# A change to a kernel

A Trainium2 kernel in raw Bass. Each change is traced through the code before it is run; then its result is given, and at the end why.

## The inputs

From the reference program:

~~~python
D_MODEL = 1024
BATCH = 1
SEQ = 512
DEPTH = 1
SSM_WIDTH = D_MODEL // 2
SSM_GROUP = 16
SSM_GROUPS = SSM_WIDTH // SSM_GROUP
SSM_STATE = 64
DT_MIN = 1e-3
DT_MAX = 1e-1
MLA_HEADS = 8
MLA_NOPE = 64
MLA_ROPE = 32
MLA_V = 64
MLA_Q_LORA = 384
MLA_KV_LORA = 256
ROPE_THETA = 10000.0
Q_BLOCK = 128
N_BRANCHES = 2
IN_SPLITS = [SSM_WIDTH,
             SSM_WIDTH + MLA_Q_LORA,
             SSM_WIDTH + MLA_Q_LORA + MLA_KV_LORA,
             SSM_WIDTH + MLA_Q_LORA + MLA_KV_LORA + MLA_ROPE]
IN_WIDTH = SSM_WIDTH + MLA_Q_LORA + MLA_KV_LORA + MLA_ROPE + N_BRANCHES * D_MODEL
MEM_TOKENS = 256
MEM_HEADS = 4
MEM_HEAD_DIM = D_MODEL // MEM_HEADS
PEER_HEADS = 8
PEER_N_KEYS = 128
PEER_EXPERTS = PEER_N_KEYS * PEER_N_KEYS
PEER_KEY_DIM = 256
PEER_HALF = PEER_KEY_DIM // 2
PEER_TOPK = 16
PEER_TOKEN_BLOCK = 128
NORM_EPS = 1e-6
kernel_name = "hybrid_s5_mla_peer_encoder"
~~~

The reference program's inputs, by name, type and shape:

~~~text
x: float32 [1, 512, 1024]
mem: float32 [1, 256, 1024]
positions: int32 [1, 512]
g_mix: float32 [1, 1024]
w_in: float32 [1, 1024, 3232]
b_gate: float32 [1, 2048]
ssm_lam_re: float32 [1, 2, 32, 64]
ssm_lam_im: float32 [1, 2, 32, 64]
ssm_log_dt: float32 [1, 2, 32]
ssm_b_re: float32 [1, 2, 32, 64, 16]
ssm_b_im: float32 [1, 2, 32, 64, 16]
ssm_c_re: float32 [1, 2, 32, 16, 64]
ssm_c_im: float32 [1, 2, 32, 16, 64]
ssm_d: float32 [1, 512]
w_ssm_glu: float32 [1, 512, 2048]
g_q_lora: float32 [1, 384]
w_uq: float32 [1, 384, 768]
g_kv_lora: float32 [1, 256]
w_ukv: float32 [1, 256, 1024]
w_mla_o: float32 [1, 512, 1024]
w_out: float32 [1, 1024, 1024]
g_mem_q: float32 [1, 1024]
g_mem_kv: float32 [1, 1024]
w_mem_q: float32 [1, 1024, 1024]
w_mem_kv: float32 [1, 1024, 2048]
w_mem_o: float32 [1, 1024, 1024]
g_peer: float32 [1, 1024]
w_peer_q: float32 [1, 1024, 2048]
peer_sub_keys: float32 [1, 8, 2, 128, 128]
peer_u: float32 [1, 16384, 1024]
peer_v: float32 [1, 16384, 1024]
g_final: float32 [1024]
~~~

## The kernel

This version passes the check below. Parts that the changes do not touch are left out, as marked.

~~~python
import math
from contextlib import ExitStack
import numpy as np
import concourse.bass as bass
import concourse.mybir as mybir
F32 = mybir.dt.float32
F32R = mybir.dt.float32r
I32 = mybir.dt.int32
U32 = mybir.dt.uint32
ALU = mybir.AluOpType
ACT = mybir.ActivationFunctionType
AX = mybir.AxisListType
P = 128
T, D = 512, 1024
NT, KD = T // P, D // P
EPS = 1e-6
SW, G, CG = 512, 32, 16
# ... lines 18 to 20 left out
GB = 8
NB = G // GB
NH, NOPE, ROPE, HV = 8, 64, 32, 64
QL, KVL = 384, 256
QD = NOPE + ROPE
MT, MH, MD = 256, 4, 256
PH, NK, KH, TOPK = 8, 128, 128, 16
NHS = 2 * PH
NG = NT * PH
VEC = {}
# ... lines 31 to 45 left out
SLOTS = 3
TOPK_STEPS = 25
SLAB = 2048
URING, VRING = 12, 12
# ... lines 50 to 64 left out
def psum_jobs():
# ... lines 66 to 98 left out
    def attend(i):
# ... lines 100 to 104 left out
        if i >= 3 and (i - 3) % NT == NT - 1:
            k += [("Om", (i - 3) // NT, d) for d in range(2)]
        return k
    for m in range(KD):
        j.append(("Qm", m))
        if m >= 2:
# ... lines 111 to 120 stand in the diff
    u = []
    for i in range(KD):
        u += [(("gs", i), [("gs", i)], False), (("gm", i), [("gm", i)], False),
              (("glu", i), [("val", i), ("gate", i)], False), (("mla", i), [("mla", i)], False)]
    u += [(("out", n), [("out", n, 0), ("out", n, 1)], True) for n in range(4)]
# ... lines 126 to 132 stand in the diff
         (("c", 0), ("cq", 1)), (("c", 1), ("ckv", 0)), (("c", 2), ("kr",)),
         (("ukv",), ("K", NH - 2))]
    for i in range(KD):
        s.append((("gates", i), ("split", "gm", i)))
        s.append((("mix", i), ("split", "mla", i)))
# ... lines 138 to 144 stand in the diff
    return w[:, lo:hi].rearrange("(k p) n -> p k n", p=P)
def encoder_layer(nc, x, mem, positions, g_mix, w_in, b_gate, ssm_lam_re, ssm_lam_im, ssm_log_dt,
                  ssm_b_re, ssm_b_im, ssm_c_re, ssm_c_im, ssm_d, w_ssm_glu, g_q_lora, w_uq,
                  g_kv_lora, w_ukv, w_mla_o, w_out, g_mem_q, g_mem_kv, w_mem_q, w_mem_kv, w_mem_o,
                  g_peer, w_peer_q, peer_sub_keys, peer_u, peer_v, g_final, consts, out):
    ctx = ExitStack()
    with ctx:
        def sb(name, *shape, dt=F32):
            return ctx.enter_context(nc.sbuf_tensor(name, list(shape), dt))
        def sem(name):
            return ctx.enter_context(nc.semaphore(name))
# ... lines 156 to 162 left out
        H = sb("H", P, NT, D)
# ... lines 164 to 167 left out
        XN, XNr = shared("XN", NT * D, "XNr")
        FTm, FTr = shared("FT", KD * T, "FTr")
        FT = FTm[:, :].rearrange("p (k t) -> p k t", k=KD)
        slabs = sb("slabs", P, SLOTS * SLAB)
        WS, WSr = shared("WS", 2 * SLAB, "WSr")
        R, Rr = shared("R", 28416, "Rr")
        xn = XN[:, :].rearrange("p (t d) -> p t d", t=NT)
        def reg(lo, *shape, base=R, parts=P):
            n = int(np.prod(shape))
            v = base[0:parts, lo:lo + n]
            names = "abcd"[:len(shape)]
            if len(shape) > 1:
                v = v.rearrange(f"p ({' '.join(names)}) -> p {' '.join(names)}",
                                **dict(zip(names, shape)))
            return v
# ... lines 183 to 225 left out
        lat = [reg(21504, T), reg(22016, T)]
        latsq = Hf[:, 0:5 * T].rearrange("p (k t) -> p k t", k=5)
        mixtmp = [[reg(16384 + 512 * (5 * q + i), T) for i in range(5)] for q in range(2)]
        mixTs = [reg(12288, KD, T, base=Rr), reg(4608, KD, T, base=Rr)]
        memx = reg(0, 2, D)
        memTs = [reg(26368, KD, MT, base=Rr), reg(22528, KD, MT, base=Rr)]
# ... lines 232 to 240 stand in the diff
        keysT = reg(20992, NHS, NK)
# ... lines 242 to 248 stand in the diff
        prod = reg(25088, D)
        sc1, cand1 = reg(26112, NK), reg(26368, TOPK * TOPK)
# ... lines 251 to 263 left out
        gate = [reg(27712 + TOPK * i, TOPK) for i in range(2)]
        wgt = [reg(27744 + TOPK * i, TOPK) for i in range(2)]
# ... lines 266 to 272 stand in the diff
        slab_in = [sem(f"slab_in{i}") for i in range(SLOTS)]
        ld_u = [sem(f"ld_u{i}") for i in range(URING)]
        ld_v = [sem(f"ld_v{i}") for i in range(VRING)]
        d_cst, d_vec, d_par, d_ssm = [sem(n) for n in ("d_cst", "d_vec", "d_par", "d_ssm")]
# ... lines 277 to 283 stand in the diff
        args_done, trig_done, table_done = [sem(n) for n in ("args_done", "trig_done", "table_done")]
        vb_done, ext_done, w_done, s_done, yg_done, pow_done = [
            sem(n) for n in ("vb_done", "ext_done", "w_done", "s_done", "yg_done", "pow_done")]
        decay_set, scanned = sem("decay_set"), sem("scanned")
        lat_sq, lat_var, lat_std, lat_done = [sem(n) for n in ("lat_sq", "lat_var", "lat_std", "lat_done")]
        rope_arg, rope_sin, kr_done, qk_done = [sem(n) for n in ("rope_arg", "rope_sin", "kr_done", "qk_done")]
        negmax, p_done = sem("negmax"), sem("p_done")
        mix_done = sem("mix_done")
        x_hi, f_hi, f_lo = sem("x_hi"), sem("f_hi"), sem("f_lo")
        w_hi, w_lo = sem("w_hi"), sem("w_lo")
        mnegmax, mp_done = sem("mnegmax"), sem("mp_done")
        qw_in, q_filled, q_copied, s_filled, s_copied = [
            sem(n) for n in ("qw_in", "q_filled", "q_copied", "s_filled", "s_copied")]
        idx_ready, gates_neg, gates_exp = [sem(n) for n in ("idx_ready", "gates_neg", "gates_exp")]
        dots, gelu_done, w_ready, diag_done, v_summed = [
            sem(n) for n in ("dots", "gelu_done", "w_ready", "diag_done", "v_summed")]
        acc_taken, final_done = sem("acc_taken"), sem("final_done")
        xg_done = sem("xg_done")
# ... lines 302 to 312 left out
        def await_full(eng, key):
            b, n = place[key]
            eng.wait_ge(filled[b], n + 1)
            return ps[b]
        def empty(key):
            return drained[place[key][0]]
        def await_drained(eng, key):
            b, n = place[key]
            eng.wait_ge(drained[b], n + 1)
        plan = slab_plan()
        slab_no = {k: i for i, (k, _) in enumerate(plan)}
        def slab(key, *shape):
            s = (slab_no[key] % SLOTS) * SLAB
            n = int(np.prod(shape))
            return slabs[:, s:s + n].rearrange("p (k n) -> p k n", k=shape[0])
        def slab_parts(key):
# ... lines 329 to 331 left out
            if kind == "c" and key[1] < 2:
                lo = SW + 256 * key[1]
                return [(slab(key, 8, 256), rows(w_in, lo, lo + 256))]
            if kind == "c":
                lo = SW + 512
# ... lines 337 to 339 left out
                for i in range(2):
                    at = 128 + 64 * i
# ... lines 342 to 350 left out
            if kind == "mix":
                lo = P * key[1]
# ... lines 353 to 356 left out
            if kind == "gates":
                lo = SW + QL + KVL + ROPE + 128 * key[1]
# ... lines 359 to 361 left out
            w, lo = {"out": (w_out, 0), "mk": (w_mem_kv, 0), "mv": (w_mem_kv, D), "mq": (w_mem_q, 0),
# ... lines 363 to 369 left out
        def await_slab(pe, key):
            n = slab_no[key]
            pe.wait_ge(slab_in[n % SLOTS], slab_need[n])
        units = split_units()
        unit_no = {k: i for i, (k, _, _) in enumerate(units)}
        def unit(key):
# ... lines 376 to 386 left out
            no = unit_no[key]
            if whole:
                base, at, step = (FTr, WSr)[no % 2], 0, SLAB
            else:
                base, at, step = WSr, SLAB * (no % 2), SLAB // 2
            return src, [base[:, at + step * q:at + step * q + n].rearrange("p (k n) -> p k n", k=src.shape[1])
                         for q in range(2)]
        def unit_slab(key):
            kind, i = key
            return {"glu": ("mix", i), "mla": ("mix", i), "gs": ("gates", i), "gm": ("gates", i),
                    "mq": ("mq", i // 2)}.get(kind, key)
        def await_place(eng, no):
            key, _, whole = units[no]
            if no == 0:
                return
            if key == ("out", 0):
                await_full(eng, ("gm", KD - 1))
            elif whole != units[no - 1][2] or key == ("out", 1):
                await_full(eng, units[no - 1 - (key == ("out", 1))][1][-1])
# ... lines 406 to 414 stand in the diff
        def _(sp):
            sp.dma_start(cst[:, :], consts).then_inc(d_cst, 16)
            for i, w in enumerate((ssm_lam_re, ssm_lam_im)):
                sp.dma_start(parrow[i].rearrange("g (d p) -> g d p", d=2),
                             w[0].rearrange("d g p -> g d p")).then_inc(d_par, 16)
            sp.dma_start(dtrow, ssm_log_dt[0].rearrange("d g -> g d"), allow_slow_non_contiguous=True).then_inc(d_par, 16)
            sp.dma_start(drow[:, 0:CG], ssm_d[0].rearrange("(g c) -> g c", g=G)).then_inc(d_par, 16)
            for t in range(NT):
                sp.dma_start(xn[:, t, :], x[0, P * t:P * t + P, :]).then_inc(d_x[t], 16)
            for name, w in (("g_mix", g_mix), ("g_mem_q", g_mem_q), ("g_mem_kv", g_mem_kv),
                            ("g_peer", g_peer), ("b_gate", b_gate), ("g_q_lora", g_q_lora),
                            ("g_kv_lora", g_kv_lora)):
                lo, n = VEC[name]
                sp.dma_start(vecrow[lo:lo + n, :], w[0].rearrange("(k p) -> k p", p=P)).then_inc(d_vec, 16)
            def load_slab(n):
                key = plan[n][0]
                if n >= SLOTS:
                    last = plan[n - SLOTS][1]
                    if last[0] == "split":
                        sp.wait_ge(w_lo, unit_no[last[1:]] + 1)
                    else:
                        await_full(sp, last)
                for dst, src in slab_parts(key):
                    sp.dma_start(dst, src).then_inc(slab_in[n % SLOTS], 16)
# ... lines 439 to 442 left out
            for q in range(NB):
                await_drained(sp, ("D", q, NB - 1))
                if q:
                    await_full(sp, ("Y", q - 1))
# ... lines 447 to 452 left out
            await_full(sp, ("Y", NB - 1))
            for k in range(3):
                src = w_uq[P * k:P * k + P, :].rearrange("p (h n) -> p h n", h=NH)
                sp.dma_start(wuq[:, k, :, 0:QD], src).then_inc(d_wuq, 16)
                sp.dma_start(wuq[:, k, :, QD:QD + 16], src[:, :, NOPE + 16:QD]).then_inc(d_wuq, 16)
                sp.dma_start(wuq[:, k, :, QD + 16:P], src[:, :, NOPE:NOPE + 16]).then_inc(d_wuq, 16)
            sp.dma_start(posb, positions[0].partition_broadcast(P)).then_inc(d_pos, 16)
            sp.dma_start(H[:, :, :], x[0].rearrange("(t p) d -> p t d", p=P)).then_inc(d_res, 16)
            for n in range(6, len(plan)):
                if plan[n][0] == ("mk", 0):
                    sp.wait_ge(mix_done, KD)
                    sp.dma_start(memx, mem[0].rearrange("(t p) d -> p t d", p=P)).then_inc(d_mem, 16)
                    sp.dma_start(keyraw, peer_sub_keys[0].rearrange("h s n d -> n (h s) d")).then_inc(d_key, 16)
                if plan[n][0] == ("mo", 1):
# ... lines 467 to 482 stand in the diff
            for t in range(NT):
                sp.wait_ge(final_done, t + 1)
                sp.dma_start(out[0, P * t:P * t + P, :], xn[:, t, :]).then_inc(d_out, 16)
            sp.wait_ge(d_out, 16 * NT)
        NORMS = (NT, 2, NT, NT, NT)
        before = [sum(NORMS[:k]) for k in range(6)]
        PARTS = [(0, (0, 1, 2, 3)), (1, (0, 1)), (2, (0, 1)), (2, (2, 3)), (3, (0,)), (3, (1,)), (3, (2, 3))]
# ... lines 490 to 492 left out
        def _(act):
# ... lines 494 to 498 left out
            def copy_out(key, dst, src, scale=1.0):
                act.activation(dst, src, ACT.Copy, scale=scale).then_inc(empty(key), 1)
            def squares(part, src, scratch, kind=None):
                k, tiles = PARTS[part]
# ... lines 503 to 511 left out
                lo, hi = 16 * k + tiles[0], 16 * k + tiles[-1] + 1
                act.activation(stat[:, 8 + lo:8 + hi], stat[:, 4 + lo:4 + hi], ACT.Sqrt).then_inc(std_done, 1)
            def high(key, dst, src, scale=1.0):
                act.activation(dst, src, ACT.Copy, scale=scale).then_inc(x_hi, 1)
            def split(no):
                if no >= len(units):
                    return
                src, (hi, lo) = unit(units[no][0])
                await_slab(act, unit_slab(units[no][0]))
                await_place(act, no)
                act.activation(hi, src, ACT.Copy).then_inc(w_hi, 1)
# ... lines 523 to 680 left out
            for i in range(KD):
# ... lines 682 to 684 left out
                for n, kind in enumerate(("gs", "gm")):
                    b = await_full(act, (kind, i))
                    c = VEC["b_gate"][0] + KD * n + i
                    act.activation(s[1 + n], b[:, :], ACT.Sigmoid,
                                   bias=vec[:, c:c + 1]).then_inc(empty((kind, i)), 1)
                    split(4 * i + 2 + n)
                b = await_full(act, ("gate", i))
                act.activation(s[0], b[:, :], ACT.Sigmoid).then_inc(empty(("gate", i)), 1)
# ... lines 693 to 706 left out
            split(unit_no[("mq", 0)])
            split(unit_no[("mq", 1)])
            for q in range(4):
                b = await_full(act, ("keyT", q))
                copy_out(("keyT", q), keysT[:, 4 * q:4 * q + 4, :].rearrange("p k n -> p (k n)"), b[:, :])
            features("g_mem_q", "hT", hTs[0], T, parts=True)
# ... lines 713 to 726 stand in the diff
                b = await_full(act, ("Qm", m))
                copy_out(("Qm", m), QmT[:, m, :], b[:, :])
                if m + 2 < KD:
                    split(unit_no[("mq", m + 2)])
                if m >= 2:
                    attend(2 * m - 4)
# ... lines 733 to 740 stand in the diff
                    c = VEC["g_peer"][0] + n
                    ins = act.activation(FT[:, n, P * t:P * t + P], b[:, P * n:P * n + P], ACT.Copy, scale=vec[:, c:c + 1])
                ins.then_inc(empty(("p0", t, 0)), 1)
# ... lines 744 to 758 stand in the diff
                    copy_out(("pT", k), FT[:, k, 2 * P:T], b[:, 2 * P:T], scale=vec[:, c:c + 1])
            def queries_out(h, s, first=False):
                act.wait_ge(q_filled, h * 2 + (s + 1))
                if not first:
                    act.wait_ge(s_filled, h * 2 + (s - 1))
                cols = slice(2 * P if first else 0, T)
                act.activation(qhs[s][:, cols], ps[4 + s][:, cols], ACT.Copy).then_inc(q_copied, 1)
            def gate_exponentials(g):
                act.wait_ge(gates_neg, g + 1)
                act.activation(ex, cv, ACT.Exp, bias=nmx, accum_out=esum).then_inc(gates_exp, 1)
            def gelu_of(g):
                act.wait_ge(dots, (g + 1) * TOPK)
                act.activation(gel, act_row, ACT.Gelu_apprx_tanh).then_inc(gelu_done, 1)
            def diagonals(g, t, first=False, slots=range(TOPK)):
                act.wait_ge(w_ready, g + 1)
                for s in slots:
                    if not first:
                        act.wait_ge(v_summed, g * TOPK + (s - DRING + 1))
# ... lines 777 to 783 stand in the diff
                    if not last or t < 2:
                        gate_exponentials(g + 2)
                    if last and t == NT - 1:
                        diagonals(g, t)
# ... lines 788 to 805 stand in the diff
            head(PH - 1, last=True)
            final_root(2)
            final_root(3)
        @block.vector
        def _(dve):
# ... lines 811 to 821 left out
            def low(key, dst, src, hi, scale=None):
                highs[0] += 1
                dve.wait_ge(x_hi, highs[0])
                if scale is None:
                    ins = dve.tensor_tensor(dst, src, hi, ALU.subtract)
                else:
                    ins = dve.scalar_tensor_tensor(dst, src, scale, hi, ALU.mult, ALU.subtract)
                ins.then_inc(empty(key), 1)
# ... lines 830 to 834 left out
            def split(no):
                if no >= len(units):
                    return
                src, (hi, lo) = unit(units[no][0])
                await_slab(dve, unit_slab(units[no][0]))
                await_place(dve, no)
                dve.wait_ge(w_hi, no + 1)
                dve.tensor_tensor(lo, src, hi, ALU.subtract).then_inc(w_lo, 1)
            def normalise(part, src, dst):
                k, tiles = PARTS[part]
                lo, hi = 16 * k + tiles[0], 16 * k + tiles[-1] + 1
# ... lines 846 to 903 left out
            for r in range(2):
                px, py = 34 + 8 * r, 50 + 8 * r
                base = 16 + 9 * r
# ... lines 907 to 957 left out
            def scaled_latents(k):
                first, n, src, name = ((0, 2, ckvT, "g_kv_lora"), (2, 3, cqT, "g_q_lora"))[k]
# ... lines 960 to 1111 left out
            for n in range(4):
                b = await_full(dve, ("Km", n))
                dve.tensor_copy(KmT[:, 2 * n:2 * n + 2, :].rearrange("p m t -> p (m t)"), b[:, :]).then_inc(empty(("Km", n)), 1)
                split(unit_no[("mk", 0)] + n + 2)
            for n in range(4):
                b = await_full(dve, ("Vm", n))
                dve.tensor_copy(Vm[:, :, 256 * n:256 * n + 256],
                                b[:, :].rearrange("p (t n) -> p t n", t=2)).then_inc(empty(("Vm", n)), 1)
                split(unit_no[("mv", 0)] + n + 2)
            low_features("g_mem_q", "hT", hTs, T)
            def attend(i):
# ... lines 1123 to 1126 left out
                if 2 <= i < MH * NT + 2:
                    h, qt = divmod(i - 2, NT)
                    b = await_full(dve, ("PTm", i - 2))
                    if h >= 2:
# ... lines 1131 to 1141 stand in the diff
                if m >= 2:
                    attend(2 * m - 4)
# ... lines 1144 to 1162 stand in the diff
                    c = VEC["g_peer"][0] + 4 + n
                    ins = dve.tensor_scalar(FT[:, 4 + n, P * t:P * t + P], b[:, P * n:P * n + P], vec[:, c:c + 1], None, ALU.mult)
# ... lines 1165 to 1178 stand in the diff
                ins.then_inc(c_loop, 1)
                dve.wait_ge(c_loop, count[0])
# ... lines 1181 to 1186 left out
            def scores(h, first=False):
                for s in range(2):
                    dve.wait_ge(s_filled, h * 2 + (s + 1))
                    t0 = 2 if first else 0
                    lstep(dve.tensor_copy(SC[:, t0:, s, :],
                                          ps[6 + s][:, P * t0:].rearrange("p (t n) -> p t n", n=NK)))
                dve.sem_inc(s_copied, 1)
            def topk(t):
# ... lines 1195 to 1212 left out
                dve.sem_inc(idx_ready, 1)
            def gates_of(g, t):
                dve.wait_ge(gates_exp, g + 1)
                lstep(dve.reciprocal(rinv, esum))
                lstep(dve.tensor_scalar(gate[t % 2], ex, rinv, None, ALU.mult))
            def dot_products(g, t, slots=range(TOPK)):
                for s in slots:
                    i = g * TOPK + s
                    dve.wait_ge(ld_u[i % URING], (i // URING + 1) * 16)
                    dve.tensor_tensor_reduce(prod, Ub[i % URING], xn[:, t, :], 1.0, 0.0, ALU.mult, ALU.add,
                                             act_row[:, s:s + 1]).then_inc(dots, 1)
                    dve.wait_ge(dots, g * TOPK + (s + 1))
            def weights(g, t):
                dve.wait_ge(gelu_done, g + 1)
                lstep(dve.tensor_tensor(wgt[t % 2], gel, gate[t % 2], ALU.mult))
                dve.sem_inc(w_ready, 1)
            def take_sum(g, t):
                dve.wait_ge(v_summed, (g + 1) * TOPK)
                for n in range(2):
                    h = H[:, t, 512 * n:512 * n + 512]
# ... lines 1233 to 1247 stand in the diff
                    if ahead:
                        gates_of(g + 2, t)
            def final_variance(t):
                step(dve.tensor_tensor_reduce(prod, H[:, t, :], H[:, t, :], 1.0, 0.0, ALU.mult, ALU.add, sumsq(4, t)))
                dve.tensor_scalar(stat[:, 68 + t:69 + t], sumsq(4, t), 1.0 / D, EPS, ALU.mult, ALU.add).then_inc(var_done, 1)
            def final_rows(t):
# ... lines 1254 to 1256 left out
                dve.scalar_tensor_tensor(xn[:, t, :], H[:, t, :], c, gfrow, ALU.mult, ALU.mult).then_inc(final_done, 1)
            def early_scores(t):
                b = await_full(dve, ("s0", t))
                lstep(dve.tensor_copy(SC[:, t, :, :], b[:, 0:2 * NK].rearrange("p (s n) -> p s n", s=2)))
# ... lines 1261 to 1289 stand in the diff
            head(PH - 1, last=True)
            for t in range(NT - 1):
# ... lines 1292 to 1300 left out
        def _(pe):
            def turn(key, pieces):
                b = take(pe, key)
                for dst, src in pieces(b):
                    n = src.shape[0]
                    last = pe.transpose(dst, src, ident[0:n, 0:n])
                last.then_inc(full(key), 1)
            def product(key, groups, ready=None):
                b = take(pe, key)
                for m, (dst, terms) in enumerate(groups(b)):
                    for n, (lhs, rhs) in enumerate(terms):
                        if ready and m == 0 and n * KD % len(terms) == 0:
                            ready(n * KD // len(terms))
                        last = pe.matmul(dst, lhs, rhs, start=(n == 0), stop=(n == len(terms) - 1))
                last.then_inc(full(key), 1)
            def columns(t):
                return slice(P * t, P * t + P)
            def three(lhs, rhs):
                def terms(ks, by_tile=False):
                    pairs = ((0, 0), (1, 0), (0, 1))
                    order = [(k, q) for k in range(ks) for q in pairs] if by_tile else [(k, q) for q in pairs for k in range(ks)]
                    return [(lhs(a, k), rhs(b, k)) for k, (a, b) in order]
                return terms
# ... lines 1324 to 1463 left out
            for n in range(4):
                pe.wait_ge(w_lo, unit_no[("out", n)] + 1)
                w = unit(("out", n))[1]
                for p in range(2):
                    first = (n, p) == (0, 0)
# ... lines 1469 to 1501 left out
            def attend(i):
                h, qt = divmod(i, NT)
                if i < MH * NT:
                    if qt == 0:
                        await_drained(pe, ("Qm", 2 * h))
                        await_drained(pe, ("Qm", 2 * h + 1))
# ... lines 1508 to 1522 left out
            for m in range(KD):
                memory_query(m)
                if m >= 2:
                    attend(2 * m - 4)
# ... lines 1527 to 1543 stand in the diff
                    turn(("p0", t, half), lambda b: [(b[:, columns(n)], xn[:, t, columns(4 * half + n)]) for n in range(4)])
            def early_query(t):
                product(("q0", t), lambda b: [
                    (b[:, columns(s)], [(qw[:, k, columns(s)], FT[:, k, columns(t)]) for k in range(KD)])
                    for s in range(2)], lambda k: await_drained(pe, ("p0", t, k // 4)))
# ... lines 1549 to 1568 stand in the diff
            for k in range(KD):
                await_drained(pe, ("pT", k))
            def queries(h, s, first=False):
                if s == 0 and not first:
                    pe.wait_ge(qw_in, h * 16)
                cols = slice(2 * P if first else 0, T)
                for k in range(KD):
                    ins = pe.matmul(ps[4 + s][:, cols], qw[:, k, columns(s)], FT[:, k, cols],
                                    start=(k == 0), stop=(k == KD - 1))
                ins.then_inc(q_filled, 1)
            def scores(h, s, first=False):
                pe.wait_ge(q_copied, h * 2 + (s + 1))
                if not first:
                    pe.wait_ge(s_copied, h)
                for t in range(2 if first else 0, NT):
# ... lines 1584 to 1590 stand in the diff
                    i = g * TOPK + s
                    pe.wait_ge(ld_v[i % VRING], (i // VRING + 1) * 16)
                    pe.wait_ge(diag_done, g * TOPK + (s + 1))
                    for n in range(2):
# ... lines 1595 to 1608 stand in the diff
            queries(0, 1, first=True)
            scores(0, 0, first=True)
            scores(0, 1, first=True)
            head(0, first=True)
# ... lines 1613 to 1616 left out
        def _(pool):
# ... lines 1618 to 1670 left out
            def output_matrices(q):
                for half in range(2):
                    lo = GB * q + NB * half
# ... lines 1674 to 1688 left out
            output_matrices(0)
            table_level(5)
# ... lines 1691 to 1704 stand in the diff
            def u_row(g, t, s):
                i = g * TOPK + s
                if i >= URING:
                    pool.wait_ge(dots, i - (URING - 1))
                gather(Ub[i % URING], peer_u, idx[t], s, ld_u[i % URING])
            def v_row(g, t, s):
                i = g * TOPK + s
                if i >= VRING:
# ... lines 1713 to 1719 stand in the diff
                        pool.wait_ge(idx_ready, g + 2)
# ... lines 1721 to 1734 stand in the diff
                head(h)
            head(PH - 1, last=True)
# ... lines 1737 to 1756 left out
~~~

## The check

Each version is built for the chip and then run in the instruction-level simulator with its race detector on. The run must end, and the outputs must be finite and agree with the reference within bounds. A version can fail by a data race, a semaphore race, a deadlock, NaN or inf, wrong values, a read of memory that it has not written, or a refusal by the build. The simulator fills memory that was never written with NaN and refuses most reads of bytes that still belong to an earlier tile.

## Change 1, to the kernel above

~~~diff
--- before.py
+++ after.py
@@ -111,10 +111,11 @@
             j += attend(2 * m - 4) + attend(2 * m - 3)
     for i in range(2 * KD - 4, MH * NT + 3):
         j += attend(i)
-    j += [("mo", n) for n in range(4)]
-    j += [("late", 0, 2), ("p0", 0, 0), ("p0", 0, 1), ("late", 0, 3), ("q0", 0), ("s0", 0)]
-    j += [("p0", 1, 0), ("p0", 1, 1), ("late", 1, 2), ("q0", 1), ("s0", 1)]
-    j += [("late", 1, 3)] + [("late", n, t) for n in (2, 3) for t in (2, 3)]
+    j += [("mo", 0, n) for n in range(4)]
+    j += [("mo", 1, 0), ("p0", 0, 0), ("p0", 0, 1), ("mo", 1, 1), ("q0", 0), ("s0", 0)]
+    j += [("mo", 1, 2), ("mo", 1, 3), ("mo", 2, 0), ("mo", 3, 0)]
+    j += [("p0", 1, 0), ("p0", 1, 1), ("mo", 2, 1), ("q0", 1), ("s0", 1)]
+    j += [("mo", 3, 1)] + [("mo", t, n) for n in (2, 3) for t in (2, 3)]
     j += [("pT", k) for k in range(KD)]
     return j
 def split_units():
@@ -126,7 +127,6 @@
     u += [(("mk", n), [("Km", n)], True) for n in range(4)]
     u += [(("mv", n), [("Vm", n)], True) for n in range(4)]
     u += [(("mq", m), [("Qm", m)], False) for m in range(KD)]
-    u += [(("mo", n), [("mo", n)], True) for n in range(4)]
     return u
 def slab_plan():
     s = [(("u", 0), ("u", 3)), (("u", 1), ("u", 3)),
@@ -138,7 +138,7 @@
     for kind in ("out", "mk", "mv"):
         s += [((kind, n), ("split", kind, n)) for n in range(4)]
     s += [(("mq", n), ("split", "mq", 2 * n + 1)) for n in range(4)]
-    s += [(("mo", n), ("split", "mo", n)) for n in range(4)]
+    s += [(("mo", n), ("mo", 3, n)) for n in range(2)]
     s.append((("pq", 0), ("pT", KD - 1)))
     return s
 def rows(w, lo, hi):
@@ -232,9 +232,9 @@
         KmT, Vm = reg(2048, KD, MT), reg(9728, 2, D)
         hTs = [FTs[1], reg(4608, KD, T, base=Rr)]
         QmT = reg(12288, KD, T)
-        OmTs = [reg(24320, KD, 2 * P, base=Rr), reg(26368, KD, 2 * P, base=Rr)]
-        OmF = [reg(8704, 4, 2 * P), reg(19456, 4, 2 * P)]
-        late_w = [XN[:, 2048:4096].rearrange("p (k n) -> p k n", k=KD), reg(4608, KD, 256), reg(6656, KD, 256)]
+        OmT01 = reg(24064, 2, KD, P)
+        OmT = [OmT01[:, 0], OmT01[:, 1], reg(8704, KD, P), reg(19456, KD, P)]
+        mo_late = [XN[:, 2048:4096].rearrange("p (k n) -> p k n", k=KD), reg(4608, KD, 256)]
         Pmm = [reg(16384, MT), reg(16640, MT)]
         PTm = [reg(16896, 2, T), reg(17920, 2, T)]
         keyraw = reg(18944, NHS, KH)
@@ -242,7 +242,7 @@
         qhs = [reg(0, T), reg(512, T)]
         qh2 = reg(0, 2, T)
         SC = reg(1024, NT, 2, NK)
-        Vb = [reg(3072 + D * i, D) for i in range(VRING)]
+        Vb = [reg(at, D) for at in (10240, 11264, 12288, 13312, 14336, 3072, 7168, 4096, 5120, 6144, 8192, 9216)]
         diag = [reg((19456 if i < 8 else 1024) + P * i, P) for i in range(DRING)]
         gprow = reg(23040, D)
         gfrow = reg(24064, D)
@@ -266,7 +266,7 @@
         act_row = reg(27776, TOPK)
         gel = reg(27792, TOPK)
         junk = reg(17408, D)
-        junk2 = reg(19456, D)
+        junk1, junk2 = reg(24064, D), reg(19456, D)
         ps = [ctx.enter_context(nc.psum_tensor(f"bank{i}", [P, 512], F32)) for i in range(8)]
         filled = [sem(f"filled{i}") for i in range(8)]
         drained = [sem(f"drained{i}") for i in range(8)]
@@ -277,7 +277,7 @@
         d_x = [sem(f"d_x{t}") for t in range(NT)]
         d_res, d_wuq, d_pos, d_mem, d_key = [sem(n) for n in ("d_res", "d_wuq", "d_pos", "d_mem", "d_key")]
         d_grow, d_frow, d_out, d_within = sem("d_grow"), sem("d_frow"), sem("d_out"), sem("d_within")
-        d_late = [sem(f"d_late{i}") for i in range(3)]
+        d_late = [sem(f"d_late{i}") for i in range(2)]
         c_dve, c_act, c_pool, c_loop = [sem(n) for n in ("c_dve", "c_act", "c_pool", "c_loop")]
         sq_done, var_done, std_done, xn_done = [sem(n) for n in ("sq_done", "var_done", "std_done", "xn_done")]
         ones_set, zeros_set, par_rows = [sem(n) for n in ("ones_set", "zeros_set", "par_rows")]
@@ -406,9 +406,10 @@
             elif no >= 2:
                 await_full(eng, units[no - 2][1][-1])
         qw = slab(("pq", 0), 8, 256)
-        Ub = [slabs[:, D * i:D * i + D] for i in range(2 * SLOTS)
-              if i // 2 != slab_no[("pq", 0)] % SLOTS] + [WS[:, D * i:D * i + D] for i in range(4)] + \
-            [reg(3072 + D * i, D) for i in range(VRING, 16)]
+        Ub = [WS[:, D * i:D * i + D] for i in range(4)] + [reg(15360 + D * i, D) for i in range(4)]
+        for n in range(2):
+            at = SLAB * (slab_no[("mo", n)] % SLOTS)
+            Ub += [slabs[:, at + D * i:at + D * i + D] for i in range(2)]
         assert len(Ub) == URING
         block = ctx.enter_context(nc.Block())
         @block.sync
@@ -467,16 +468,13 @@
                     await_full(sp, ("Vm", 3))
                     sp.dma_start(gprow, g_peer[0].partition_broadcast(P)).then_inc(d_grow, 16)
                     await_full(sp, ("hT", KD - 1))
-                    sp.dma_start(late_w[0], rows(w_mem_o, 0, 256)).then_inc(d_late[0], 16)
+                    sp.dma_start(mo_late[0], rows(w_mem_o, 512, 768)).then_inc(d_late[0], 16)
                 load_slab(n)
-                if plan[n][0] == ("mo", 3):
-                    await_full(sp, ("Qm", KD - 1))
-                    for i in range(1, 3):
-                        sp.dma_start(late_w[i], rows(w_mem_o, 256 * i, 256 * i + 256)).then_inc(d_late[i], 16)
-            await_full(sp, ("mo", 3))
+            await_full(sp, ("Qm", KD - 1))
+            sp.dma_start(mo_late[1], rows(w_mem_o, 768, 1024)).then_inc(d_late[1], 16)
+            await_full(sp, ("mo", 1, 3))
+            sp.wait_ge(sq_done, 6)
             sp.dma_start(gfrow, g_final.partition_broadcast(P)).then_inc(d_frow, 16)
-            await_full(sp, ("late", 0, 3))
-            sp.dma_start(late_w[0], rows(w_mem_o, 768, 1024)).then_inc(d_late[0], 16)
             for h in range(1, PH):
                 sp.wait_ge(q_filled, h * 2)
                 sp.dma_start(qw, rows(w_peer_q, h * 256, h * 256 + 256)).then_inc(qw_in, 16)
@@ -713,14 +711,14 @@
             def attend(i):
                 if i < MH * NT:
                     exponentials(i, "Sm", MT, Pmm, mnegmax, MD ** -0.5, 92, "PTm")
-                if i in (12, 15):
-                    split(unit_no[("mo", i // 15)])
                 if i >= 3 and (i - 3) % NT == NT - 1:
                     h = (i - 3) // NT
                     for d in range(2):
                         b = await_full(act, ("Om", h, d))
-                        act.activation(OmF[h // 2][:, 2 * (h % 2) + d, :], b[:, 256:512], ACT.Copy)
-                        high(("Om", h, d), OmTs[0][:, 2 * h + d, :], b[:, 0:256])
+                        act.activation(OmT01[:, :, 2 * h + d, :],
+                                       b[:, 0:2 * P].rearrange("p (t n) -> p t n", t=2), ACT.Copy)
+                        act.activation(OmT[2][:, 2 * h + d, :], b[:, 2 * P:3 * P], ACT.Copy)
+                        copy_out(("Om", h, d), OmT[3][:, 2 * h + d, :], b[:, 3 * P:T])
             for q in range(4):
                 await_full(act, ("keyT", q))
             for m in range(KD):
@@ -733,8 +731,6 @@
                     attend(2 * m - 3)
             for i in range(2 * KD - 4, MH * NT + 3):
                 attend(i)
-            split(unit_no[("mo", 2)])
-            split(unit_no[("mo", 3)])
             def early_features(t):
                 b = await_full(act, ("p0", t, 0))
                 for n in range(4):
@@ -744,15 +740,7 @@
             def early_query(t):
                 b = await_full(act, ("q0", t))
                 copy_out(("q0", t), qh2[:, :, P * t:P * t + P], b[:, 0:2 * P].rearrange("p (s n) -> p s n", s=2))
-            squares(4, H, junk, lambda n, t: ("mo", n))
-            squares(5, H, junk, lambda n, t: ("mo", n))
-            early_features(0)
-            early_query(0)
-            early_features(1)
-            early_query(1)
             def later_features():
-                await_full(act, ("late", 3, 3))
-                squares(6, H, junk2, lambda n, t: ("late", n, t))
                 for k in range(KD):
                     b = await_full(act, ("pT", k))
                     c = VEC["g_peer"][0] + k
@@ -777,7 +765,7 @@
                     act.activation(diag[s % DRING], ident, ACT.Copy,
                                    scale=wgt[t % 2][:, s:s + 1]).then_inc(diag_done, 1)
             def head(h, first=False, last=False):
-                for t in range(NT):
+                for t in range(1 if first else 0, NT):
                     g = h * NT + t
                     if t < 2 and not last:
                         queries_out(h + 1, t)
@@ -788,18 +776,30 @@
                         final_root(0)
                         final_root(1)
                     else:
-                        diagonals(g, t, first and t == 0)
+                        diagonals(g, t)
                     if not last or t < NT - 1:
                         gelu_of(g + 1)
             def final_root(t):
                 act.wait_ge(var_done, len(PARTS) + t + 1)
                 act.activation(stat[:, 72 + t:73 + t], stat[:, 68 + t:69 + t], ACT.Sqrt).then_inc(std_done, 1)
+            squares(4, H, junk1, lambda n, t: ("mo", t, n))
+            early_features(0)
+            early_query(0)
             gate_exponentials(0)
+            squares(5, H, junk1, lambda n, t: ("mo", t, n))
+            early_features(1)
+            early_query(1)
             gate_exponentials(1)
+            squares(6, H, junk2, lambda n, t: ("mo", t, n))
+            gelu_of(0)
             later_features()
+            diagonals(0, 0, True, range(8))
             queries_out(0, 0, True)
             queries_out(0, 1, True)
-            gelu_of(0)
+            diagonals(0, 0, True, range(8, TOPK))
+            gate_exponentials(2)
+            queries_out(1, 0)
+            gelu_of(1)
             head(0, first=True)
             for h in range(1, PH - 1):
                 head(h)
@@ -1131,11 +1131,6 @@
                         await_full(dve, ("Om", h - 2, 1))
                     dve.tensor_copy(PTm[h % 2][:, :, P * qt:P * qt + P],
                                     b[:, 0:MT].rearrange("p (k q) -> p k q", k=2)).then_inc(empty(("PTm", i - 2)), 1)
-                if i >= 3 and (i - 3) % NT == NT - 1:
-                    h = (i - 3) // NT
-                    for d in range(2):
-                        b = await_full(dve, ("Om", h, d))
-                        low(("Om", h, d), OmTs[1][:, 2 * h + d, :], b[:, 0:256], OmTs[0][:, 2 * h + d, :])
             for m in range(KD):
                 if m + 2 < KD:
                     split(unit_no[("mq", m + 2)])
@@ -1144,19 +1139,19 @@
                     attend(2 * m - 3)
             for i in range(2 * KD - 4, MH * NT + 3):
                 attend(i)
-            for n in range(4):
-                b = await_full(dve, ("mo", n))
-                h = H[:, 0:2, 256 * n:256 * n + 256]
-                dve.tensor_tensor(h, b[:, :].rearrange("p (t n) -> p t n", t=2), h,
-                                  ALU.add).then_inc(empty(("mo", n)), 1)
-                if n < 2:
-                    if n == 0:
-                        dve.wait_ge(w_lo, unit_no[("mo", 2)])
-                    split(unit_no[("mo", 2)] + n)
-            for n in range(4):
-                await_drained(dve, ("mo", n))
-            normalise(4, H, xn)
-            normalise(5, H, xn)
+            def mem_out(*pieces):
+                for t, n in pieces:
+                    b = await_full(dve, ("mo", t, n))
+                    h = H[:, t, 256 * n:256 * n + 256]
+                    dve.tensor_tensor(h, b[:, 0:256], h, ALU.add).then_inc(empty(("mo", t, n)), 1)
+            def normal_tiles(part, *tiles):
+                for t in tiles:
+                    for n in range(4):
+                        await_drained(dve, ("mo", t, n))
+                normalise(part, H, xn)
+            mem_out((0, 0), (0, 1), (0, 2), (0, 3))
+            normal_tiles(4, 0)
+            mem_out((1, 0))
             def early_features(t):
                 b = await_full(dve, ("p0", t, 1))
                 for n in range(4):
@@ -1165,14 +1160,10 @@
                 ins.then_inc(empty(("p0", t, 1)), 1)
             def gained(t):
                 dve.tensor_tensor(xn[:, t, :], xn[:, t, :], gprow, ALU.mult).then_inc(xg_done, 1)
-            def later(*pieces):
-                for n, t in pieces:
-                    b = await_full(dve, ("late", n, t))
-                    h = H[:, t, 256 * n:256 * n + 256]
-                    dve.tensor_tensor(h, b[:, 0:256], h, ALU.add).then_inc(empty(("late", n, t)), 1)
             early_features(0)
             dve.wait_ge(d_grow, 16)
             gained(0)
+            mem_out((1, 1))
             count = [0]
             def lstep(ins):
                 count[0] += 1
@@ -1233,15 +1224,14 @@
                     lstep(dve.tensor_tensor(h, ps[2 * (t % 2) + n][:, :], h, ALU.add))
                 dve.sem_inc(acc_taken, 1)
             def head(h, first=False, last=False):
-                for t in range(NT):
+                for t in range(1 if first else 0, NT):
                     g = h * NT + t
                     ahead = not last or t < 2
                     if t == 2 and not last:
                         scores(h + 1)
                     if ahead:
                         topk((t + 2) % NT)
-                    if not first or t:
-                        take_sum(g + (-1), (t - 1) % NT)
+                    take_sum(g + (-1), (t - 1) % NT)
                     if not last or t < NT - 1:
                         dot_products(g + 1, (t + 1) % NT)
                         weights(g + 1, (t + 1) % NT)
@@ -1261,29 +1251,35 @@
                 dve.sem_inc(empty(("s0", t)), 1)
             early_scores(0)
             topk(0)
+            mem_out((1, 2), (1, 3))
+            normal_tiles(5, 1)
+            dve.wait_ge(xg_done, 1)
+            dot_products(0, 0, range(1))
             early_features(1)
             gained(1)
-            later((0, 2), (0, 3), (1, 2))
+            dot_products(0, 0, range(1, 6))
+            mem_out((2, 0), (3, 0), (2, 1))
             gates_of(0, 0)
             early_scores(1)
-            later((1, 3))
             topk(1)
-            later((2, 2), (2, 3))
+            mem_out((3, 1), (2, 2))
+            dot_products(0, 0, range(6, 13))
+            mem_out((3, 2), (2, 3), (3, 3))
+            dot_products(0, 0, range(13, TOPK))
+            normal_tiles(6, 2, 3)
+            weights(0, 0)
             gates_of(1, 1)
-            dve.wait_ge(xg_done, 1)
-            dot_products(0, 0, range(URING))
-            later((3, 2), (3, 3))
-            for n in range(4):
-                for t in (2, 3):
-                    await_drained(dve, ("late", n, t))
-            normalise(6, H, xn)
-            dot_products(0, 0, range(URING, TOPK))
+            dve.wait_ge(xg_done, 2)
+            dot_products(1, 1, range(8))
             await_full(dve, ("pT", KD - 1))
             gained(2)
             gained(3)
             scores(0, first=True)
+            topk(2)
             dve.wait_ge(xg_done, NT)
-            weights(0, 0)
+            dot_products(1, 1, range(8, TOPK))
+            weights(1, 1)
+            gates_of(2, 0)
             head(0, first=True)
             for h in range(1, PH - 1):
                 head(h)
@@ -1527,17 +1523,14 @@
                     attend(2 * m - 3)
             for i in range(2 * KD - 4, MH * NT + 3):
                 attend(i)
-            for n in range(4):
-                pe.wait_ge(w_lo, unit_no[("mo", n)] + 1)
-                w = unit(("mo", n))[1]
-                product(("mo", n), lambda b: [
-                    (b[:, 256 * t:256 * t + 256],
-                     three(lambda a, k: OmTs[a][:, k, columns(t)], lambda a, k: w[a][:, k, :])(KD, n == 0))
-                    for t in range(2)], None if n else lambda k: await_drained(pe, ("Om", k // 2, k % 2)))
-            def late(n, t):
-                pe.wait_ge(d_late[n % 3], 16 * (n // 3 + 1))
-                product(("late", n, t), lambda b: [
-                    (b[:, 0:256], [(OmF[k // 4][:, k % 4, columns(t - 2)], late_w[n % 3][:, k, :]) for k in range(KD)])])
+            def mem_out(t, n):
+                if n < 2:
+                    await_slab(pe, ("mo", n))
+                else:
+                    pe.wait_ge(d_late[n - 2], 16)
+                w = slab(("mo", n), 8, 256) if n < 2 else mo_late[n - 2]
+                product(("mo", t, n), lambda b: [(b[:, 0:256], [(OmT[t][:, k, :], w[:, k, :]) for k in range(KD)])],
+                        (lambda k: await_drained(pe, ("Om", k // 2, k % 2))) if (t, n) == (0, 0) else None)
             def early_turns(t):
                 pe.wait_ge(xn_done, before[3] + 1 + t)
                 for half in range(2):
@@ -1549,20 +1542,26 @@
                 await_drained(pe, ("q0", t))
                 product(("s0", t), lambda b: [
                     (b[:, columns(s)], [(qhs[s][:, columns(t)], keysT[:, s, :])]) for s in range(2)])
+            for n in range(4):
+                mem_out(0, n)
+            mem_out(1, 0)
+            early_turns(0)
+            mem_out(1, 1)
             for q in range(4):
                 await_drained(pe, ("keyT", q))
             await_slab(pe, ("pq", 0))
-            late(0, 2)
-            early_turns(0)
-            late(0, 3)
             early_query(0)
+            mem_out(1, 2)
+            mem_out(1, 3)
+            mem_out(2, 0)
+            mem_out(3, 0)
             early_turns(1)
-            late(1, 2)
+            mem_out(2, 1)
             early_query(1)
-            late(1, 3)
+            mem_out(3, 1)
             for n in (2, 3):
                 for t in (2, 3):
-                    late(n, t)
+                    mem_out(t, n)
             pe.wait_ge(xn_done, before[4])
             for k in range(KD):
                 turn(("pT", k), lambda b: [(b[:, columns(t)], xn[:, t, columns(k)]) for t in (2, 3)])
@@ -1584,7 +1583,7 @@
                     keys = keysT[:, h * 2 + s, :]
                     ins = pe.matmul(ps[6 + s][:, columns(t)], qhs[s][:, columns(t)], keys, start=True, stop=True)
                 ins.then_inc(s_filled, 1)
-            def group(g, t, taken=True, then=None):
+            def group(g, t, taken=True, between=None):
                 if taken:
                     pe.wait_ge(acc_taken, g - 1)
                 for s in range(TOPK):
@@ -1595,14 +1594,22 @@
                         last = pe.matmul(ps[2 * (t % 2) + n][:, :], diag[s % DRING], Vb[i % VRING][:, 512 * n:512 * n + 512],
                                          start=(s == 0), stop=(s == TOPK - 1))
                     last.then_inc(v_summed, 1)
-                    if then and s == TOPK // 2:
-                        scores(*then)
+                    if between and s in between:
+                        between[s]()
             def head(h, first=False, last=False):
                 for t in range(NT):
-                    then = (h + 1, t) if t < 2 and not last else None
-                    if then:
+                    more = t < 2 and not last
+                    if first and t == 0:
+                        between = {7: lambda: queries(h + 1, 0)}
+                    elif first and t == 1:
+                        queries(h + 1, 1)
+                        between = {3: lambda: scores(h + 1, 0), TOPK // 2: lambda: scores(h + 1, 1)}
+                    elif more:
                         queries(h + 1, t)
-                    group(h * NT + t, t, taken=not first or t >= 2, then=then)
+                        between = {TOPK // 2: lambda: scores(h + 1, t)}
+                    else:
+                        between = None
+                    group(h * NT + t, t, taken=not first or t >= 2, between=between)
             for b in range(8):
                 pe.wait_ge(drained[b], uses[b])
             queries(0, 0, first=True)
@@ -1691,14 +1698,6 @@
             pool.sem_inc(table_done, 1)
             for q in range(1, NB):
                 output_matrices(q)
-            for no in (unit_no[("mo", 0)], unit_no[("mo", 1)]):
-                src, (hi, lo) = unit(units[no][0])
-                await_slab(pool, unit_slab(units[no][0]))
-                await_place(pool, no)
-                await_full(pool, ("Qm", KD - 1))
-                pool.wait_ge(w_lo, no)
-                pool.wait_ge(w_hi, no + 1)
-                pool.tensor_tensor(lo, src, hi, ALU.subtract).then_inc(w_lo, 1)
             def gather(dst, table, ix, s, signal):
                 pool.indirect_dma_start(out=dst, out_offset=None, in_=table,
                                         in_offset=bass.IndirectOffsetOnAxis(ap=ix[:, s:s + 1], axis=0)).then_inc(signal, 16)
@@ -1713,7 +1712,7 @@
                     pool.wait_ge(v_summed, i - (VRING - 1))
                 gather(Vb[i % VRING], peer_v, idx[t], s, ld_v[i % VRING])
             def head(h, first=False, last=False):
-                for t in range(NT):
+                for t in range(1 if first else 0, NT):
                     g = h * NT + t
                     more = not last or t < NT - 1
                     if more:
@@ -1721,14 +1720,22 @@
                     for s in range(TOPK):
                         if more:
                             u_row(g + 1, (t + 1) % NT, s)
-                        if not first or t or s >= VRING:
-                            v_row(g, t, s)
-            await_full(pool, ("mo", 3))
+                        v_row(g, t, s)
             pool.wait_ge(idx_ready, 1)
             for s in range(TOPK):
+                if s in (8, 10):
+                    await_full(pool, ("mo", 3, (s - 8) // 2))
                 u_row(0, 0, s)
-            await_full(pool, ("late", 3, 3))
-            for s in range(VRING):
+            for s in range(4):
+                v_row(0, 0, s)
+            pool.wait_ge(idx_ready, 2)
+            for s in range(TOPK):
+                u_row(1, 1, s)
+                if s + 4 == 7:
+                    await_full(pool, ("mo", 3, 3))
+                if s + 4 < VRING:
+                    v_row(0, 0, s + 4)
+            for s in range(VRING, TOPK):
                 v_row(0, 0, s)
             head(0, first=True)
             for h in range(1, PH - 1):
~~~

### Trace

1. Diff in order.
   - `psum_jobs`: the `mo` and `late` jobs become sixteen `("mo", t, n)`.
   - `split_units`: four `mo` units go. `slab_plan`: `mo` shrinks to two slabs, last reader `("mo", 3, n)`.
   - Buffers: `OmT01` 24064..26112, `OmT[2]` 8704..9728, `OmT[3]` 19456..20480, `mo_late`, a new `Vb` order, `junk1` at 24064, `Ub` over WS, 15360..19456 and the two `mo` slabs.
   - `d_late`: two semaphores. SP: loads of `mo_late`, `gfrow` after `("mo", 1, 3)` and `sq_done` 6.
   - ACT: Om copied in plain fp32, `squares` 4 to 6 interleaved with the PEER prologue, `await_full(act, ("late", 3, 3))` gone.
   - DVE: `mem_out`, `normal_tiles`, dot products hoisted, the loop starts at t = 1.
   - PE: `mem_out` and a `between` table. Pool: the split block goes and the gathers are reordered.

2. Do PE issue and job order agree? Jobs: mo(0,0..3), mo(1,0), p0 pair, mo(1,1), q0, s0, mo(1,2), mo(1,3), mo(2,0), mo(3,0), p0 pair, mo(2,1), q0, s0, mo(3,1), (2,2), (3,2), (2,3), (3,3). PE calls follow exactly this. DVE drains all sixteen pieces once, in the same relative order.

3. Om drain. Formerly ACT incremented `x_hi` and DVE incremented `drained`. Both the `high` and `low` calls for Om are gone, so `highs[0]` stays in step, and `copy_out` gives the one increment after the third activation. The Trainium skill's PSUM page calls the ScalarE queue strict FIFO, and only ACT now reads those banks. PE waits on all eight Om pieces through `ready` at (0,0), since `n * KD % len(terms)` is 0 for each of eight terms. Operands are fp32 SBUF on both sides and the output is 256 fp32 columns in one bank: legal.

4. Space and first writers. `OmT01` ends at 26112, below `sc1`; `gprow` ends at 24064, where it starts. `memTs[1]` 22528..24576 was read by PE before any Om. `OmT[3]` lies in `keyraw` 18944..20992, and ACT waits for every keyT. `mo_late[1]` 4608..6656 replaces `hTs[1]` after `await_full(sp, ("Qm", KD - 1))`; `mo_late[0]` takes columns 512..768 and `mo_late[1]` 768..1024, as PE expects.

5. Gathers. `Ub` 0..7 start after `idx_ready` 1, reached only through s0 of tile 0, so attention is over. `Ub` 8 waits for mo(3,0) and `Ub` 10 for mo(3,1), the last readers of those slabs. `Vb` 0..6 are 10240..15360, 3072..4096 and 7168..8192, all clear of `mo_late[1]` and `OmT[2]`; `Vb` 7 waits for mo(3,3). Row i = 16+s waits `dots` ≥ 5+s. These close.

6. Prologue cycle? DVE: `dot_products(0, 0, range(6, 13))` needs u row 10, hence mo(3,1), already consumed by the preceding `mem_out`. Row 12 needs dots 1, row 15 needs dots 4. The normalisation of tiles 2 and 3 follows dot 16, and `gelu_of(0)` sits after `squares(6, ...)`, while `weights(0, 0)` sits after `normal_tiles(6, 2, 3)`; no ring appears. `act_row` 0..7 is rewritten by group 1 only after `weights` has waited for `gelu_done` 1.

7. Loop handoff. The prologue supplies topk(2), dots and weights of group 1 and gates_of(2,0), the work of the omitted t = 0. ACT `queries_out(1, 0)` needs `q_filled` 3, given by `between[7]` in group 0; all sixteen diagonals precede it. V rows 12..15 wait for `v_summed` 1..4 and get them. `scores(1, 0)` at slot 3 of group 1 needs `q_copied` 3 and `s_copied` 1; `scores(1, 1)` at slot 8 needs `q_copied` 4, from ACT's first call in its loop. Pool's `idx_ready` 3 comes from topk(2). No deadlock.

8. Scratch overlays, taken singly. `junk1` 24064..25088 is exactly `OmT[0]`; `squares(4)` names keys mo(0,n), whose drains follow PE's reads. `prod` at 25088 is `OmT[1]`; the first dot follows DVE's wait for mo(1,3). `gfrow` waits for `sq_done` 6, and part 5 is the sixth part; that holds if each part increments once, in lines left out.

9. What about `junk2`, 19456..20480? It is exactly `OmT[3]`. PE reads `OmT[3]` last in mo(3,3), issued after mo(2,3). The old code put `await_full(act, ("late", 3, 3))` before `squares(6, H, junk2, ...)`, when the overlapped buffer was `OmF[1]`. The diff deletes that wait and keeps the overlay.

10. Follow part 6, tiles (2, 3). The keys are `("mo", t, n)`. If the body waits tile by tile, the square of tile 2 starts once mo(2,0..3) are drained. DVE performs `mem_out((3, 2), (2, 3), (3, 3))`: the (2,3) add posts a drain before DVE has waited for (3,3). ACT may then write 19456..20480 while PE reads `OmT[3][:, k, :]` for mo(3,3). ACT's preceding waits, `gate_exponentials(1)` and `early_query(1)`, descend from s0 and q0 of tile 1, both before mo(3,1), so neither covers mo(3,3).

11. The closing possibility is a body that waits for every tile's keys before its first activation; then the drain of (3,3) precedes both writes. The deciding body is in lines 503 to 511, left out. In the earlier code such a body would have made the deleted explicit wait redundant; its presence points, without proof, to per-tile waits. Part 4 and part 5 have one tile each and cannot show the difference.

12. Remaining: the dots issued between tile-1 topk and (2,3) give PE time to finish, but elapsed time is not an order. `diag` slots 0..7 share the region, yet ACT writes them after `weights(0, 0)`, which follows DVE's wait for all tile-3 drains.

13. Weighing. Counts, job order, gather gates and handoff close. The riskiest access is ACT's first `junk2` write against PE's mo(3,3) read of `OmT[3]`; no printed line closes it once the old wait is removed, and only an unseen all-tiles wait would. The forecast leans to an SBUF data race there, with a substantial chance of a pass if the hidden body waits for both tiles up front.

Verdict before the run: it fails with a data race (chance of passing: 48 in 100).

### Result

The version failed with a data race.

~~~text
RaceCondition: Single-core race (core 0)
WRITE(R) without proper synchronization with prior op READ(R) which is PE instruction #2791, but this WRITE is only synchronized with PE instructions through #2790.
Prior Instruction I-11340 :  PE Matmult wait:S[drained3]>=40 out=[dt.float32@bank3_set:[[512, 128], [1, 256]]] in=[dt.float32@R_set+4608:[[28416, 128], [1, 256]], dt.float32@R_set+19456:[[28416, 128], [1, 128]]] start_tensor_calc=True stop_tensor_calc=False tile_size=(128, 128) tile_position=(0, 0) 
Current Instruction I-1262 : ACT Activation wait:S[drained2]>=41 out=[dt.float32@R_set+19456:[[28416, 128], [1, 1024]], dt.float32@stat_set+50:[[104, 128], [1, 1]]] in=[dt.float32@H_set+2048:[[4096, 128], [1, 1024]], 0, 1, 0] func=ActivationFunctionType.Square  update:S[c_act]++1
~~~

## Trying a fix

Steps 9 and 10 found it: ACT's tile-2 Square (input `H_set+2048`) writes `R_set+19456`, `junk2`, after `drained2>=41`; PE #2791, the `mo(3,3)` matmul waiting on `drained3>=40`, still reads `OmT[3]`. A wait for `mo(3,3)` must return.

~~~diff
--- before.py
+++ after.py
@@ -791,4 +791,5 @@
             early_query(1)
             gate_exponentials(1)
+            await_full(act, ("mo", 3, 3))
             squares(6, H, junk2, lambda n, t: ("mo", t, n))
             gelu_of(0)
~~~

The fill of `mo(3,3)` comes from its last matmul, the last read of `OmT[3]`, so both `junk2` writes follow it. PE and DVE reach that piece without `gelu_of(0)` or anything after `squares(6, ...)`, so no wait cycle is added, and no count changes. `junk1`, `prod` and the gathers have printed waits of their own. The remaining risk is a second fault in the reordered PEER prologue that the first race hid. Chance of passing: 82 in 100.

The patched version passed the check.

The run confirms that one wait for `("mo", 3, 3)` removes the race and that no second fault stops the check; the patched version was not run on a chip. It cures the fault and keeps the change whole, giving up only the overlap of tile 2's square with that product. The forecast's "printed waits of their own" is too strong for `junk1`: only its keys are printed, and the body of `squares` is left out.

## Why change 1 failed

A scratch write needs an order after the last reader of every byte it covers; a drain of an earlier product, posted before the draining engine has waited for that reader, gives none. The message shows the `junk2` write ordered only through PE #2790, while #2791, a matmul of `mo(3,3)`, reads the same bytes. The Trainium skill's overview calls unsynchronised concurrent access to one memory a real hazard. Before the change, `await_full(act, ("late", 3, 3))` protected the overlay, then `OmF[1]`.

On a chip. It could compute tile 3 from squared values; this is not run.

The trace in hindsight. Steps 9 and 10 decided it and hold. Step 11 rested on the left-out `squares` body and said so; the message settles it, because the square of tile 2 was not ordered after tile 3's last product, so the body does not wait for all tiles first. Step 8 also rested on left-out lines, for one increment of `sq_done` per part; the patched version's pass is consistent with that.

To carry over. When a change renames or removes a late wait on one engine, list which scratch overlays it protected and check that the remaining order puts each scratch write after the last reader of every operand whose bytes it covers, not merely after the readers for the tile being processed.
